# A change to a kernel

A Trainium2 kernel in Tile. Each change is traced through the code before it is run; then its result is given, and at the end why.

## The inputs

From the reference program:

~~~python
D_MODEL = 1024
BATCH = 1
SEQ = 512
DEPTH = 1
ATTN_HEADS = 8
KV_HEADS = 2
HEAD_DIM = 64
Q_PER_KV = ATTN_HEADS // KV_HEADS
ATTN_WIDTH = ATTN_HEADS * HEAD_DIM
KV_WIDTH = KV_HEADS * HEAD_DIM
SSM_WIDTH = D_MODEL - ATTN_WIDTH
SSM_GROUP = 16
SSM_GROUPS = SSM_WIDTH // SSM_GROUP
SSM_STATE = 64
CMP_BLOCK = 32
CMP_STRIDE = 16
CMP_HIDDEN = 256
SEL_BLOCK = 64
SEL_TOPN = 16
WINDOW = 512
Q_BLOCK = 128
FORCE_SCORE = 1.0e4
ROPE_THETA = 10000.0
FFN_DIM = 2816
CONV_WIDTH = 3
NORM_EPS = 1e-6
IN_WIDTH = ATTN_WIDTH + 6 * KV_WIDTH + 3 * ATTN_HEADS + SSM_WIDTH
_first_inputs = first_inputs
_narrow_inputs = first_inputs
DEPTH_2 = 2
N_MIXERS = 2
CONV_EXPAND = 2
CONV_WIDTH_2 = D_MODEL * CONV_EXPAND
CONV_K = 3
HEADS_PER_GROUP = D_MODEL // HEAD_DIM
DILATED_GROUPS = ((128, 1), (512, 4), (2048, 16))
N_GROUPS = len(DILATED_GROUPS)
ATTN_WIDTH_2 = HEADS_PER_GROUP * HEAD_DIM
QKV_COLS = N_GROUPS * 3 * ATTN_WIDTH_2
BLOCK = 128
N_BUCKETS = 32
MAX_DISTANCE = 2048
def setup_inputs(seed=0):
    out = dict(first_inputs(seed))
    for name, value in second_inputs(seed + 1).items():
        if name != "x":
            out[name + "_2"] = value
    return out
def setup_inputs(seed=0):
    import zlib
    import numpy as np
    out = dict(_drawn_inputs(seed))
    spreads = {}
    factors = {'lam_re': 6.098,
     'attn_norm_2': 7.107,
     'attn_q_gain_2': 8.0,
     'attn_k_gain_2': 8.0,
     'rel_bias_2': 4.01}
    for name, (base, spread) in spreads.items():
        noise = np.random.default_rng([zlib.crc32(name.encode()), seed]).standard_normal(out[name].shape)
        drawn = base * np.exp(spread * noise) if base else spread * noise
        out[name] = jnp.asarray(drawn.astype(out[name].dtype))
    for name, factor in factors.items():
        out[name] = (out[name] * factor).astype(out[name].dtype)
    return out
~~~

## The kernel

This version passes the check below. Parts that the changes do not touch are left out, as marked.

~~~python
import math
from contextlib import ExitStack
import numpy as np
import concourse.bass as bass
import concourse.tile as tile
from concourse import mybir
from concourse.masks import make_identity
F32 = mybir.dt.float32
F32R = mybir.dt.float32r
BF = mybir.dt.bfloat16
I32 = mybir.dt.int32
AF = mybir.ActivationFunctionType
OP = mybir.AluOpType
AX = mybir.AxisListType
PSUM = bass.MemoryType.PSUM
D = 1024
S = 512
# ... lines 18 to 25 left out
        self.tiles = tiles
# ... lines 27 to 30 left out
def build(tc, A, out, dump=None, stop=None):
    nc = tc.nc
    dma = nc.sync.dma_start
    V = nc.vector
    P = nc.gpsimd
    def act(o, i, fn=AF.Copy, **kw):
        return nc.scalar.activation(o, i, fn, **kw)
    mm = nc.tensor.matmul
    TS = V.tensor_scalar
# ... lines 40 to 42 left out
    with ExitStack() as top:
        cst = top.enter_context(tc.tile_pool(name="cst", bufs=1, reuse_waits="tile"))
        W = {}
        sml = top.enter_context(tc.tile_pool(name="sml", bufs=2, reuse_waits="tile"))
        acc = pst = pss = pso = None
        psum = top.enter_context(ExitStack())
        def divide(*bufs):
            nonlocal acc, pst, pss, pso
            psum.close()
            p = {}
            for n, b in zip(("acc", "pst", "pss", "pso"), bufs):
                p[n] = p[b] if isinstance(b, str) else psum.enter_context(tc.tile_pool(name=n, bufs=b, space=PSUM))
            acc, pst, pss, pso = p.values()
        divide(3, 2, 2, 1)
        dr = top.enter_context(tc.tile_pool(name="dr", bufs=1, space=bass.MemoryType.DRAM))
        def bank(pool):
            b = pool.tile([128, 512], F32, name="bank")
            return b
        def split(src, hi, lo, scale=None, eng=None):
            if scale is None:
                act(hi, src)
                (eng or V).tensor_tensor(lo, src, f(hi), op=OP.subtract)
            else:
                act(hi, src, AF.Copy, scale=scale)
                V.scalar_tensor_tensor(lo, src, scale, f(hi), op0=OP.mult, op1=OP.subtract)
        def wload(ap, k, c, gain=None, eng=None, part=None, step=None):
            pieces = []
            step = step or max(1, 1024 // c)
            for k0 in range(0, k, step) if part is None else [part * step]:
# ... lines 72 to 78 stand in the diff
                    split(raw[:, :n], hi[:, :n], lo[:, :n], eng=eng)
                else:
                    for q in range(kn):
                        sl = slice(q * c, (q + 1) * c)
                        split(raw[:, sl], hi[:, sl], lo[:, sl], scale=gain[:, k0 + q:k0 + q + 1])
                pieces.append((hi[:, :n].rearrange("p (k c) -> p k c", k=kn),
                               lo[:, :n].rearrange("p (k c) -> p k c", k=kn), k0, kn))
            return pieces
        def gemm_b(outs, xh, xl, w, parts=None):
            for n, h in parts or [(n, None) for n in range(len(w))]:
                wh, wl, k0, kn = w[n]
                tok = slice(0, S) if h is None else slice(h * 256, h * 256 + 256)
                for ps, j in outs:
                    i = 0
                    for a, b in ((wh, xh), (wh, xl), (wl, xh)):
                        for q in range(kn):
                            mm(ps[:, tok], a[:, q, j * 128:(j + 1) * 128], b[:, k0 + q, tok],
                               start=n == 0 and i == 0 and h != 1,
                               stop=n == len(w) - 1 and i == 3 * kn - 1, skip_group_check=h is not None)
                            i += 1
        def gemm_a(banks, xh, xl, w, first=True, last=True, base=0):
            for n, (wh, wl, k0, kn) in enumerate(w):
                for outs in banks:
                    i = 0
                    for a, b in ((xh, wh), (xh, wl), (xl, wh)):
                        for q in range(kn):
                            for o, (ps, tok) in enumerate(outs):
                                mm(ps, a[:, base + k0 + q, tok], b[:, q, :],
                                   start=first and n == 0 and i == 0 and o == 0,
                                   stop=last and n == len(w) - 1 and i == 3 * kn - 1, skip_group_check=True)
                            i += 1
# ... lines 110 to 119 left out
        def rsqrt(x, shape, tag, pool=sml):
# ... lines 121 to 130 left out
        def mean_rsqrt(ss, shape, tag, inv):
            ms = sml.tile(shape, F32, name="rs_m" + tag)
            V.tensor_scalar(ms, ss, inv, EPS, op0=OP.mult, op1=OP.add)
            return rsqrt(ms, shape, tag)
# ... lines 135 to 139 left out
        def load_x(residues=True):
            nonlocal x
            x = cst.tile([128, 4, D], F32, name="x")
            tiles = A["x"].rearrange("(m r) c -> r m c", r=4) if residues else A["x"].rearrange("(t p) c -> t p c", t=4)
# ... lines 144 to 161 left out
        xss = cst.tile([128, 2, 4, 4], F32, name="xss")
        def ada_rows(n0, n1, i0, pool, bufs, at):
            pb = bank(at)
            for i, n in ((i0, n0), (i0 + 1, n1)):
                for r in range(2):
                    raw = pool.tile([128, 1024], F32, name="adaw", bufs=bufs)
# ... lines 168 to 172 left out
        def ada_cols(s, ns, pc):
# ... lines 174 to 176 left out
            for i, n in enumerate(ns):
                which, part = divmod(n, 4)
                slot = (1, 0, 4, 3, 2, 5)[which]
                o = mods[:, slot * 8 + part * 2: slot * 8 + part * 2 + 2]
                V.tensor_add(o, pc[:, :2 * m].rearrange("p (h i) -> p i h", i=m)[:, i], bada[:, n * 2:n * 2 + 2])
                if which in (1, 4):
                    g = cols[:, 0 if which == 1 else 8:][:, part * 2:part * 2 + 2]
# ... lines 184 to 187 left out
            s = pool.tile([128, 256], F32, name="adas")
            V.tensor_copy(s, pb[:, :256])
            ada_cols(s, (n0, n1), pb[:, 256:])
        def ada(which):
            half = which in asum
            for pb in ada_rows(which * 4 + 2 * half, which * 4 + 2 * half + 1, 2 * half, b1p, 2, acc):
                pass
            if not half:
                asum[which] = sml.tile([128, 256], F32, name="asum", bufs=3)
                V.tensor_copy(asum[which], pb[:, :256])
            else:
                s = asum[which]
                V.tensor_tensor(s, s, pb[:, :256], op=OP.add)
                ada_cols(s, range(which * 4, which * 4 + 4), pb[:, 256:])
        asum = {}
        def gate_rows(slot, tiles):
            for h, g in enumerate(tiles):
                pb = bank(acc)
                for k in range(4):
                    c = slot * 8 + h * 4 + k
                    d = sml.tile([128, 128], F32, name="gdiag")
                    V.tensor_scalar(d, ident, mods[:, c:c + 1], None, op0=OP.mult)
                    mm(pb[:, k * 128:(k + 1) * 128], ones, d, start=k == 0, stop=k == 3, skip_group_check=True)
                act(g, pb)
        W["p"] = top.enter_context(tc.tile_pool(name="wp", bufs=3, reuse_waits="tile"))
        b1 = top.enter_context(ExitStack())
        b1p = b1.enter_context(tc.tile_pool(name="b1p", bufs=1, side="right"))
        csil = b1p.tile([128, 8, 35], F32, name="csil")
        V.memset(csil, 0.0)
# ... lines 217 to 240 stand in the diff
                rf = rs[:, 2:4]
            xn = []
            for q in range(2):
                t = b1p.tile([128, D], F32, name="adaw", bufs=2)
                V.tensor_scalar(t, x[:, 2 * g + q, :], rs[:, q:q + 1], None, op0=OP.mult)
                xn.append(t)
            return xn, rf
        def x_normed(pool):
            ss = sml.tile([128, 4], F32, name="nss1")
            for t in range(4):
                sq = pool.tile([128, D], BF, name="nsq1")
                act(sq, x[:, t, :], AF.Square, accum_out=ss[:, t:t + 1])
            rs = mean_rsqrt(ss, [128, 4], "n1", 1.0 / D)
            for t in range(4):
                if t % 2:
                    act(x[:, t, :], x[:, t, :], scale=rs[:, t:t + 1])
                else:
                    V.tensor_scalar(x[:, t, :], x[:, t, :], rs[:, t:t + 1], None, op0=OP.mult)
            return [[x[:, 2 * g + q, :] for q in range(2)] for g in range(2)]
        def norm_t(xh, xl, scale, bias, pool, first=False):
            def turned(g, kp, xn):
# ... lines 262 to 267 left out
                for a in range(2):
                    k = 2 * kp + a
                    src = pt[:, a * 256:(a + 1) * 256]
                    tok = slice(g * 256, (g + 1) * 256)
                    if bias is None:
                        act(xh[:, k, tok], src, AF.Copy, scale=scale[:, k:k + 1])
                        V.scalar_tensor_tensor(xl[:, k, tok], src, scale[:, k:k + 1],
                                               f(xh[:, k, tok]), op0=OP.mult, op1=OP.subtract)
                    else:
                        t = pool.tile([128, 256], F32, name="ntmp", bufs=4)
                        act(t, src, AF.Identity, scale=scale[:, k:k + 1], bias=bias[:, k:k + 1])
                        act(xh[:, k, tok], t)
                        (P if a else V).tensor_tensor(xl[:, k, tok], t, f(xh[:, k, tok]), op=OP.subtract)
# ... lines 281 to 288 left out
                    turned(g, kp, xn)
                rfs.append(rf)
            if twice:
                for g in range(2):
# ... lines 293 to 346 stand in the diff
            xh = ffp.tile([128, 8, S], F32R, name="xh")
            xl = ffp.tile([128, 8, S], F32R, name="xl")
            hh = ffp.tile([128, 11, S], F32R, name="hh")
            hl = ffp.tile([128, 11, S], F32R, name="hl")
            taps = ffp.tile([128, 44, 4], F32, name="taps")
            dma(taps, A["conv_taps"].rearrange("p (a b) -> p a b", a=44))
            gf = ffp.tile([128, D], F32, name="gf")
            dma(gf, bass.AP(tensor=A["normf_g"].tensor, offset=0, ap=[[0, 128], [1, D]]))
# ... lines 355 to 357 left out
            for half in range(2):
                for i in range(11):
                    j = half * 11 + i
                    if j == 0:
                        both = gemm_two(xh, xl, A["w_up"][0], A["w_up"][1])
                    if j < 2:
                        pbs = both[j]
                    else:
                        w = wload(A["w_up"][j], 8, 256)
                        pbs = [bank(acc), bank(acc)]
# ... lines 368 to 382 left out
        with ExitStack() as ph:
            cvp = ph.enter_context(tc.tile_pool(name="cvp", bufs=1, reuse_waits="tile"))
            tmp = ph.enter_context(tc.tile_pool(name="cvt", bufs=2, reuse_waits="tile"))
            xh = cvp.tile([128, 8, S], F32R, name="xh")
            xl = cvp.tile([128, 8, S], F32R, name="xl")
# ... lines 388 to 393 left out
            for half in range(2):
                for i in range(8):
# ... lines 396 to 411 left out
                    if j > 0:
                        wb = wload(A["conv_w_in"][2 * j + 1], 8, 256)
                        pb = bank(acc)
                        pz = bank(acc)
# ... lines 416 to 427 left out
def block1_mix(tc, nc, E):
    A, dr, sml, W, acc, pst, pss, pso = (E[k] for k in ("A", "dr", "sml", "W", "acc", "pst", "pss", "pso"))
    token_banks, proj_out, gate_rows, gains = (E[k] for k in ("token_banks", "proj_out", "gate_rows", "gains"))
    bank, split, wload, gemm_a, gemm_b = (E[k] for k in ("bank", "split", "wload", "gemm_a", "gemm_b"))
    mean_rsqrt, ident, ones, norm_t, mods = (E[k] for k in ("mean_rsqrt", "ident", "ones", "norm_t", "mods"))
    dma, V, P, act, mm, dmp, natural = (E[k] for k in ("dma", "V", "P", "act", "mm", "dmp", "natural"))
    ada, stop, cst, load_x = (E[k] for k in ("ada", "stop", "cst", "load_x"))
    transpose = nc.tensor.transpose
    TT = V.tensor_tensor
    STT = V.scalar_tensor_tensor
    TS = V.tensor_scalar
# ... lines 439 to 441 left out
    xh = xp.tile([128, 8, S], F32R, name="xh")
    xl = xp.tile([128, 8, S], F32R, name="xl")
# ... lines 444 to 450 left out
    tb = t5.enter_context(tc.tile_pool(name="s5t", bufs=1, side="right", reuse_waits="tile"))
# ... lines 452 to 470 left out
        for t, src in ((bin_, A["ssm_bc"][:, 0:512].rearrange("p (a g c) -> p a g c", a=2, g=16)),
                       (cc_, A["ssm_bc"][:, 512:1024].rearrange("p (a g c) -> p a g c", a=2, g=16)),
                       (dd, A["ssm_d"]), (e16, A["eye16"])):
# ... lines 474 to 476 left out
        dma(bass.AP(tensor=kd.tensor, offset=kd.offset, ap=[[240, 128], [240 * 128, 4], [1, 112]]),
            zt[:, None, :].to_broadcast([128, 4, 112]))
    for _ in E["ada_steps"](0, 4, n1p, 11, pst):
# ... lines 480 to 505 left out
    ap_ = ctx.enter_context(tc.tile_pool(name="at1", bufs=1, reuse_waits="tile"))
# ... lines 507 to 509 left out
    gate = ap_.tile([128, 4, 24], F32, name="gate")
# ... lines 511 to 517 left out
    at = cx.enter_context(tc.tile_pool(name="at2", bufs=1, reuse_waits="tile"))
# ... lines 519 to 529 left out
        TS(k, t, 1.4426950408889634, 12582912.0, op0=OP.mult, op1=OP.add)
# ... lines 531 to 536 left out
        TS(p, p, 1.0, None, op0=OP.add)
        TS(k.bitcast(I32), k, 8388608.0, 127.0 * 8388608.0, op0=OP.mult, op1=OP.add)
        TT(p, p, k, op=OP.mult)
# ... lines 540 to 543 left out
    TT(ls, lr, step, op=OP.mult)
    mag = exp_of(ls, 16)
    th, nk = small(), small()
    TT(th, li, step, op=OP.mult)
# ... lines 548 to 559 left out
    TT(cs, sh, sh, op=OP.mult)
# ... lines 561 to 573 left out
        TT(a1, ar, brb, op=OP.mult)
        TT(a2, ai, bib, op=OP.mult)
        TT(orr, a1, a2, op=OP.subtract)
# ... lines 577 to 591 left out
    for _ in range(3):
        nr, ni, nm = small(), small(), small()
        cmul(nr[:, :, None], ni[:, :, None], ur[:, :, None], ui[:, :, None], ur, ui, [128, 16, 1])
        TT(nm, m8, m8, op=OP.mult)
# ... lines 596 to 605 left out
    TT(t1, lr, lr, op=OP.mult)
    TT(t2, li, li, op=OP.mult)
    TT(den, t1, t2, op=OP.add)
    V.reciprocal(den, den)
    TS(nre, pr[:, :, 1], -1.0, None, op0=OP.add)
    TT(t1, nre, lr, op=OP.mult)
    TT(t2, pi[:, :, 1], li, op=OP.mult)
    TT(fr, t1, t2, op=OP.add)
    TT(fr, fr, den, op=OP.mult)
    TT(t1, pi[:, :, 1], lr, op=OP.mult)
    TT(t2, nre, li, op=OP.mult)
    TT(fi, t1, t2, op=OP.subtract)
    TT(fi, fi, den, op=OP.mult)
# ... lines 619 to 647 left out
        pr_ = pr[:, g, :, None].to_broadcast([128, 4, 9, 16])
# ... lines 649 to 687 left out
        TT(dst_l, pt, f(dst_h), op=OP.subtract)
# ... lines 689 to 698 left out
        pbs = [bank(acc), bank(acc)]
        gemm_a(token_banks(pbs, natural), xh, xl, w)
        for b, pb in enumerate(pbs):
# ... lines 702 to 716 left out
        pbs = [bank(acc), bank(acc)]
        gemm_a(token_banks(pbs, natural), xh, xl, w)
        for b, pb in enumerate(pbs):
# ... lines 720 to 733 left out
    bt = sx.enter_context(tc.tile_pool(name="bt2", bufs=1, side="right", reuse_waits="tile"))
# ... lines 735 to 741 left out
        s2 = bt.tile([128, 4, 64], F32, name="s2")
# ... lines 743 to 752 left out
        TT(s2, vi, ei, op=OP.mult)
        TT(sx_[:, 1], vi, er, op=OP.mult)
        TT(s4, vr, ei, op=OP.mult)
# ... lines 756 to 775 left out
        s2 = bt.tile([128, 4, 64], F32, name="s2")
        s3 = bt.tile([128, 4, 64], F32, name="s3")
        s4 = bt.tile([128, 4, 64], F32, name="s4")
        TT(s1, zr, er, op=OP.mult)
        P.tensor_tensor(s2, zi, ei, op=OP.mult)
        TT(s3, zi, er, op=OP.mult)
        P.tensor_tensor(s4, zr, ei, op=OP.mult)
# ... lines 783 to 788 left out
        py = bank(pss)
# ... lines 790 to 810 left out
            w1 = E["b1p"].tile([128, 1024], F32, name="adaw", bufs=2)
# ... lines 812 to 862 left out
        pbs = [bank(acc), bank(acc)]
        gemm_a(token_banks(pbs, natural), xh, xl, w)
        for b, pb in enumerate(pbs):
# ... lines 866 to 878 left out
    halves = {"efhijlmn"[i]: (lambda i=i: ada(2 + i // 2)) for i in range(8)}
# ... lines 880 to 897 left out
    at = ctx.enter_context(tc.tile_pool(name="at3", bufs=2, reuse_waits="tile"))
# ... lines 899 to 902 left out
    xh = xp.tile([128, 8, S], F32R, name="xh")
    xl = xp.tile([128, 8, S], F32R, name="xl")
# ... lines 905 to 907 left out
    gl = ctx.enter_context(tc.tile_pool(name="gl", bufs=1, side="right", reuse_waits="tile"))
# ... lines 909 to 915 left out
    TS(bg, bg, 0.5, None, op0=OP.mult)
    TS(gate, gate, 1.0, 0.5, op0=OP.add, op1=OP.mult)
    def attend(i):
# ... lines 919 to 952 left out
        def scores(kvh, br):
            prs = []
            sm_ = at.tile([128, 2, 4], F32, name="asm", bufs=3)
            for hl in range(4):
                h = kvh * 4 + hl
                ps = bank(pss)
# ... lines 959 to 964 left out
                act(p[:, :n], p[:, :n], AF.Exp, scale=-1.0, bias=sm_[:, 0, hl:hl + 1],
                    accum_out=sm_[:, 1, hl:hl + 1])
            return prs, sm_
        def products(kvh, br, prs, sm_):
# ... lines 969 to 973 left out
            for j in range(i + 1):
# ... lines 975 to 978 left out
                ptt = at.tile([128, 2, 256], F32, name="ptt", bufs=3)
# ... lines 980 to 989 left out
        sq = at.tile([128, 4, 128], F32, name="osq", bufs=1)
# ... lines 991 to 1001 left out
    def glu():
        for c in range(2):
            w = wload(A["w_glu"][c], 4, 256)
            pbs = [bank(acc), bank(acc)]
            gemm_b([(pbs[0], 0), (pbs[1], 1)], xh[:, 4:8], xl[:, 4:8], w)
            for q in range(2):
                j = 2 * c + q
                tt = gl.tile([128, S], F32, name="gt", bufs=1)
                act(tt, pbs[q], AF.Tanh, scale=0.5, bias=bg[:, j:j + 1])
# ... lines 1011 to 1014 left out
        sq = gl.tile([128, S], F32, name="ysq")
        for j in range(4):
            t = work() if j else sq
            act(t, yns[j], AF.Square)
            if j:
                P.tensor_tensor(sq, sq, t, op=OP.add)
        pq = bank(pst)
        for t in range(4):
            mm(pq[:, t:t + 1], sq[:, natural(t)], ones[:, 0:1], start=t == 0, stop=True, skip_group_check=True)
        V.tensor_copy(ssq[:, 1], pq[:, 0:4])
        for j in range(4):
            split(yns[j], xh[:, 4 + j, :], xl[:, 4 + j, :], eng=P)
    yns = []
    gt1 = [gl.tile([128, 512], F32, name=f"gt1{h}") for h in range(2)]
# ... lines 1029 to 1038 stand in the diff
    for o in ORDER2:
        todo[o]()
    dmp("mixh", f(xh))
    dmp("mixl", f(xl))
    if stop != "mix":
# ... lines 1044 to 1046 left out
def gelu(V, P, act, src, a, b):
    act(a, src, AF.Copy, scale=0.5)
    act(b, src, AF.Square)
    V.tensor_scalar(b, b, 2 * 0.044715, 2.0, op0=OP.mult, op1=OP.add)
    P.tensor_tensor(b, b, a, op=OP.mult)
    act(b, b, AF.Tanh, scale=math.sqrt(2 / math.pi))
    V.scalar_tensor_tensor(a, b, 1.0, a, op0=OP.add, op1=OP.mult)
    return a
def block2_attn(tc, nc, E):
    A, dr, sml, W, acc, pst, pss, pso = (E[k] for k in ("A", "dr", "sml", "W", "acc", "pst", "pss", "pso"))
    token_banks, proj_out = E["token_banks"], E["proj_out"]
    bank, split, wload, gemm_a, gemm_b = (E[k] for k in ("bank", "split", "wload", "gemm_a", "gemm_b"))
    mean_rsqrt, ident, ones, norm_t, cols, x = (E[k] for k in ("mean_rsqrt", "ident", "ones", "norm_t", "cols", "x"))
    dma, V, P, act, mm, dmp, natural = (E[k] for k in ("dma", "V", "P", "act", "mm", "dmp", "natural"))
    out, stop = E["out"], E["stop"]
    transpose = nc.tensor.transpose
    TT, STT, TS = V.tensor_tensor, V.scalar_tensor_tensor, V.tensor_scalar
# ... lines 1064 to 1067 left out
    with ExitStack() as ph:
        pp = ph.enter_context(tc.tile_pool(name="a2", bufs=1, reuse_waits="tile"))
        yh = pp.tile([128, 8, S], F32R, name="yh")
        yl = Planes([None] * 8)
        xh = pp.tile([128, 8, S], F32R, name="xh")
        xl = pp.tile([128, 8, S], F32R, name="xl")
        with tc.tile_pool(name="n4", bufs=1, reuse_waits="tile") as n4:
            norm_t(xh, xl, cols[:, 24:32], None, n4)
        E["b1"].close()
        at = ph.enter_context(tc.tile_pool(name="a2t", bufs=1, reuse_waits="tile"))
        gains = pp.tile([128, 6], F32, name="qkg")
        dma(gains, A["qk_gain"])
        TS(gains[:, 0:3], gains[:, 0:3], -0.125, None, op0=OP.mult)
        kbh = [pp.tile([128, 4, 2, 128], F32R, name=f"kbh{i}") for i in range(2)]
        kbl = [pp.tile([128, 4, 2, 128], F32R, name=f"kbl{i}") for i in range(2)]
        for t in kbh + kbl:
            P.memset(f(t), 0.0)
        md = dr.tile([512, 4], F32, name="md")
        wd = dr.tile([512, 2], F32, name="wd")
        v0 = None
        gz = [None] * 8
        for p in range(8):
            def gate_out(pz):
# ... lines 1091 to 1113 stand in the diff
                gemm_b([(pbs[0], 0), (pbs[1], 1)], xh, xl, w)
                v0 = at.tile([128, 4, 256], F32, name="v0", bufs=2)
                for q, pb in enumerate(pbs):
                    vt = at.tile([128, S], F32, name="ptt", bufs=3)
                    act(irm(vt), rim(pb))
                    pt = bank(pst)
                    for i in range(4):
                        transpose(pt[:, i * 128:(i + 1) * 128], vt[:, i * 128:(i + 1) * 128], ident)
                    act(v0[:, :, q * 128:q * 128 + 128], pt.rearrange("p (i c) -> p i c", i=4))
                if p > 0:
                    wz = wload(A["w_z"][p // 2], 8, 256)
# ... lines 1125 to 1158 stand in the diff
                qh = at.tile([128, S], F32R, name="qh", bufs=2)
                ql = at.tile([128, S], F32R, name="ql", bufs=2)
                gq = gains[:, g:g + 1]
                act(qh, pq, AF.Copy, scale=gq)
                STT(ql, pq, gq, f(qh), op0=OP.mult, op1=OP.subtract)
                pk = bank(pst)
                for t in range(4):
                    transpose(pk[:, t * 128:(t + 1) * 128] if g else irm(pk)[:, t], qn[:, t, 128:256], ident)
                pk3 = pk.rearrange("p (t k) -> p t k", t=4)
                for h in range(2):
                    s = slice(h * 64, h * 64 + 64)
                    gk = gains[s, 3 + g:4 + g]
                    act(kbh[kb][s, :, h, :], pk3[s], AF.Copy, scale=gk)
                    STT(kbl[kb][s, :, h, :], pk3[s], gk, f(kbh[kb][s, :, h, :]), op0=OP.mult, op1=OP.subtract)
                passes = ((qh, kbh[kb]), (qh, kbl[kb]), (ql, kbh[kb]))
                if g == 0:
                    for i in range(4):
                        ps = bank(pss)
                        j0 = max(i - 1, 0)
                        nk = i + 1 - j0
                        for n, (a, b) in enumerate(passes):
# ... lines 1180 to 1182 left out
                        for h in range(2):
# ... lines 1184 to 1188 left out
                            act(o, o, AF.Exp, scale=-1.0, bias=stat[:, 0, 0, i, h:h + 1],
                                accum_out=stat[:, 0, 1, i, h:h + 1])
                else:
                    for rr in range(2):
                        ps = bank(pss)
# ... lines 1194 to 1197 left out
                        for r in range(2):
                            for h in range(2):
# ... lines 1200 to 1204 left out
                                act(o, o, AF.Exp, scale=-1.0, bias=stat[:, g, 0, t, h:h + 1],
                                    accum_out=stat[:, g, 1, t, h:h + 1])
# ... lines 1207 to 1215 left out
            wg = at.tile([128, 3, 4, 2], F32, name="wg", bufs=2)
# ... lines 1217 to 1221 left out
            for g in range(3):
                TT(wg[:, g], negm, neg[g], op=OP.subtract)
            act(wg, wg, AF.Exp)
            for g in range(3):
                TT(den[:, g], wg[:, g], sm[g], op=OP.mult)
# ... lines 1227 to 1229 left out
            for g in range(3):
                TT(wg[:, g], wg[:, g], den[:, 0], op=OP.mult)
            dma(wd.rearrange("(p r) h -> p (r h)", r=4), wg[:, 0].rearrange("p r h -> p (r h)"))
            w0 = at.tile([128, 4, 2], F32, name="w0", bufs=2)
            for r in range(4):
                dma(w0[32 * r:32 * r + 32], wd.rearrange("(i m r) h -> r m i h", i=4, r=4)[r])
# ... lines 1236 to 1248 stand in the diff
                    for r in range(2):
                        for h in range(2):
                            t = 2 * rr + r
                            mm(po[h * 64:h * 64 + 64, natural(t)],
                               v12[:, t, (g - 1) * 128 + h * 64:(g - 1) * 128 + h * 64 + 64],
                               ptt[:, (r * 2 + h) * 128:(r * 2 + h + 1) * 128],
                               start=False, stop=False, skip_group_check=True)
            for h in range(2):
                for i in range(4):
                    b0, nk = (0, 1) if i == 0 else (2 * i - 1, 2)
                    o = P0[:, h * 7 + b0:h * 7 + b0 + nk, :]
                    TS(o, o, w0[:, i, h:h + 1], None, op0=OP.mult)
            vv = v0[:, :, (p % 2) * 128:(p % 2) * 128 + 128]
            for j in range(4):
# ... lines 1263 to 1269 left out
                ptt = at.tile([128, 512], F32, name="ptt", bufs=3)
                act(ptt[:, :nq * 256], pt[:, :nq * 256])
                for h in range(2):
                    mm(po.rearrange("p (r i m) -> p i r m", r=4, i=4)[h * 64:h * 64 + 64, j:j + nq], vv[:, j, h * 64:h * 64 + 64],
                       ptt[:, h * nq * 128:(h + 1) * nq * 128].rearrange("p (i r m) -> p i r m", i=nq, r=4),
                       start=False, stop=j == 3, skip_group_check=True)
            y = at.tile([128, S], F32, name="ptt", bufs=3)
            TT(y, po, gz[p], op=OP.mult)
# ... lines 1278 to 1288 stand in the diff
    a = {k: np.asarray(v) for k, v in inp.items()}
    A = {}
    def colmaj(v):
        return v.reshape(-1, 128).T
    def chunks(w, c):
        K, N = w.shape
        return w.reshape(K // 128, 128, N // c, c).transpose(2, 1, 0, 3).reshape(N // c, 128, -1)
    A["x"] = a["x"][0]
    A["norm_cols"] = np.concatenate([colmaj(a[k].reshape(-1)) for k in
                                     ("norm1_g", "norm2_g", "conv_norm_2", "attn_norm_2")], 1)
    A["b_ada"] = a["b_ada"].reshape(-1)
    A["b_ada_cols"] = colmaj(a["b_ada"].reshape(-1))
    A["c_cols"] = colmaj(a["c"].reshape(-1))
    A["w_ada"] = chunks(a["w_ada"][0], 256)
    w = a["w_in"][0]
    q, kc, vc, ks, vs, kw, vw, zg, zs = np.split(w, [512, 640, 768, 896, 1024, 1152, 1280, 1304], axis=1)
    perm = np.arange(512).reshape(4, 8, 16).transpose(0, 2, 1).reshape(-1)
    A["w_in_s"] = chunks(zs[:, perm], 512)
    A["w_in_a"] = chunks(np.concatenate([kc, ks, vc, vs, q], 1), 256)
    A["w_in_g"] = chunks(np.concatenate([kw, vw, zg], 1), 280)[0]
    lam = [a[k].reshape(16, 2, 64).transpose(1, 2, 0).reshape(128, 16) for k in ("lam_re", "lam_im")]
# ... lines 1310 to 1320 left out
    tb = np.concatenate([co, co, -si, si], 1).astype(f32)
    A["rope"] = tb.reshape(4, 128, 128).transpose(1, 0, 2).reshape(128, 512)
    A["pe"] = np.stack([a[k].reshape(16, 128).T for k in ("pe_k", "pe_v")])
    A["w_c1"] = np.stack([a[k][0].reshape(16, 128, 256).transpose(1, 0, 2).reshape(128, 4096)
                          for k in ("w_ck1", "w_cv1")])
    w2 = [a[k][0].reshape(2, 128, 64).transpose(1, 0, 2) for k in ("w_ck2", "w_cv2")]
    w2 = [np.concatenate([v, v], 2) for v in w2]
    A["w_c2"] = np.stack(w2, 1).reshape(128, 512)
# ... lines 1329 to 1335 left out
    A["cmp_mask"] = np.stack([np.where(ok, 0.0, BIG), np.where(ok, 1.0, 0.0)], 2).astype(f32).reshape(128, 256)
    A["w_glu"] = chunks(a["w_glu"][0][perm][:, perm], 256)
    A["b_glu_cols"] = colmaj(a["b_glu"].reshape(-1)[perm])
    A["mix_gain"] = np.concatenate([colmaj(a["attn_norm_g"].reshape(-1)), colmaj(a["ssm_norm_g"].reshape(-1)[perm])], 1)
    A["w_o"] = chunks(np.concatenate([a["w_o"][0][:512], a["w_o"][0][512:][perm]], 0), 256)
    wu = a["w_up"][0]
    ua, uv = wu[:, :FFN].reshape(D, 22, 128), wu[:, FFN:].reshape(D, 22, 128)
# ... lines 1343 to 1358 stand in the diff
    A["qk_gain"] = np.concatenate([np.tile(qg.T, (2, 1)), np.tile(kg.T, (2, 1))], 1)
    rb = a["rel_bias_2"]
    def bucket(dist):
        d = np.maximum(dist, 1).astype(f32)
        big = 16 + (np.log(d / f32(16)) / f32(math.log(2048 / 16)) * f32(16)).astype(np.int32)
# ... lines 1364 to 1366 left out
    at = 4 * (p % 32) + p // 32
# ... lines 1368 to 1374 left out
    rows = []
    for pr in range(8):
        parts = []
        for g, (ok, b) in enumerate(((ok0, b0), (ok1, b1), (ok2, b2))):
            for h in range(2):
# ... lines 1380 to 1386 stand in the diff
    from concourse.bass_utils import run_bass_kernel_spmd as _run
    nc = _bacc.Bacc("TRN2", target_bir_lowering=False, num_devices=1)
    A = pack(inputs)
    arrays, aps = {}, {}
    for k, v in A.items():
        arrays[f"in_{k}_dram"] = v
        aps[k] = nc.dram_tensor(f"in_{k}_dram", v.shape, mybir.dt.from_np(v.dtype), kind="ExternalInput").ap()
    out = nc.dram_tensor("out_0_dram", (S, D), F32, kind="ExternalOutput").ap()
# ... lines 1395 to 1397 left out
    return r.results[0]["out_0_dram"].reshape(1, S, D)
~~~

## The check

Each version is built for the chip and then run in the instruction-level simulator with its race detector on. The run must end, and the outputs must be finite and agree with the reference within bounds. A version can fail by a data race, a semaphore race, a deadlock, NaN or inf, wrong values, a read of memory that it has not written, or a refusal by the build. The simulator fills memory that was never written with NaN and refuses most reads of bytes that still belong to an earlier tile. Tile gives a tile its slot at its first write; tiles of one tag take their slots in the order in which the code first writes them, while other ready work may be reordered; a deadlock over slots is found when the kernel is built.

## Change 1, to the kernel above

~~~diff
--- before.py
+++ after.py
@@ -72,7 +72,10 @@
                 kn = min(step, k - k0)
                 n = kn * c
                 raw = W["p"].tile([128, 1024], F32, name="raw")
-                dma(raw[:, :n], ap[:, k0 * c:k0 * c + n])
+                if len(ap.shape) == 3:
+                    dma(raw[:, :n].rearrange("p (k c) -> p k c", k=kn), ap[:, k0:k0 + kn, :])
+                else:
+                    dma(raw[:, :n], ap[:, k0 * c:k0 * c + n])
                 hi = W["p"].tile([128, 1024], F32R, name="whi")
                 lo = W["p"].tile([128, 1024], F32R, name="wlo")
                 if gain is None:
@@ -217,24 +220,25 @@
         act(csil[:, :, 3], cc, AF.Silu)
         pick = b1p.tile([128, 4], F32, name="pick")
         V.tensor_reduce(pick, ident.rearrange("p (q c) -> p c q", q=4)[:, 0:4], axis=AX.X, op=OP.add)
-        def square_sums(tiles, c, n):
+        def square_sums(tiles, c0, cw, i, n):
             for t in range(tiles.start, tiles.stop):
-                sq = sml.tile([128, 256], BF, name="nsq")
-                act(sq, x[:, t, c * 256:(c + 1) * 256], AF.Square, accum_out=xss[:, n, t, c:c + 1])
+                sq = sml.tile([128, 512], BF, name="nsq", bufs=1)[:, :cw]
+                act(sq, x[:, t, c0:c0 + cw], AF.Square, accum_out=xss[:, n, t, i:i + 1])
+        parts = [4]
         ahead = []
         def scaled(g, twice=False):
             tl = slice(2 * g, 2 * g + 2)
             rf = None
             if not twice:
                 ss = sml.tile([128, 2], F32, name="nss")
-                V.tensor_reduce(ss, xss[:, 0, tl], axis=AX.X, op=OP.add)
+                V.tensor_reduce(ss, xss[:, 0, tl, :parts[0]], axis=AX.X, op=OP.add)
                 rs = mean_rsqrt(ss, [128, 2], "n", 1.0 / D)
             else:
                 ss = sml.tile([128, 4], F32, name="nss2")
                 s2, m = ss[:, 0:2], ss[:, 2:4]
-                V.tensor_reduce(m, xss[:, 0, tl], axis=AX.X, op=OP.add)
+                V.tensor_reduce(m, xss[:, 0, tl, :parts[0]], axis=AX.X, op=OP.add)
                 V.tensor_scalar(m, m, 1.0 / D, EPS, op0=OP.mult, op1=OP.add)
-                V.tensor_reduce(s2, xss[:, 1, tl], axis=AX.X, op=OP.add)
+                V.tensor_reduce(s2, xss[:, 1, tl, :parts[0]], axis=AX.X, op=OP.add)
                 V.tensor_scalar(s2, s2, 1.0 / D, None, op0=OP.mult)
                 V.scalar_tensor_tensor(s2, m, EPS, s2, op0=OP.mult, op1=OP.add)
                 rs = rsqrt(ss, [128, 4], "m")
@@ -293,54 +297,67 @@
                     for q in range(2):
                         t = x[:, 2 * g + q, :]
                         P.tensor_scalar(t, t, rfs[g][:, q:q + 1], None, op0=OP.mult)
-        def residual(ps, tiles, c, gate, last, gain=None, rs=None):
-            o = x[:, tiles, c * 256:(c + 1) * 256]
-            src = ps.rearrange("p (t c) -> p t c", t=2)
+        def residual(ps, tiles, c0, cw, i, gate, last, gain=None, rs=None):
+            o = x[:, tiles, c0:c0 + cw]
+            nt = tiles.stop - tiles.start
+            src = ps.rearrange("p (t c) -> p t c", t=nt)
             if gate is None:
                 V.tensor_add(o, src, o)
             else:
-                t = sml.tile([128, 2, 256], F32, name="rtmp", bufs=1)
-                gc = gate[c // 2][:, c % 2 * 256:c % 2 * 256 + 256]
+                t = sml.tile([128, 512], F32, name="rtmp", bufs=1).rearrange("p (t c) -> p t c", t=nt)
+                gc = gate[c0 // 512][:, c0 % 512:c0 % 512 + cw]
                 if rs is None:
-                    V.tensor_tensor(t, src, gc[:, None, :].to_broadcast([128, 2, 256]), op=OP.mult)
+                    V.tensor_tensor(t, src, gc[:, None, :].to_broadcast([128, nt, cw]), op=OP.mult)
                 else:
-                    for q in range(2):
+                    for q in range(nt):
                         k = q if rs.shape[1] == 2 else tiles.start + q
                         V.scalar_tensor_tensor(t[:, q], src[:, q], rs[:, k:k + 1], gc, op0=OP.mult, op1=OP.mult)
-                (V if c == 3 and last else P).tensor_tensor(o, o, t, op=OP.add)
+                (V if last and c0 + cw == D else P).tensor_tensor(o, o, t, op=OP.add)
             if last:
-                square_sums(tiles, c, 0)
+                square_sums(tiles, c0, cw, i, 0)
                 if gain is not None:
-                    V.tensor_tensor(o, o, gain[:, None, c * 256:(c + 1) * 256].to_broadcast([128, 2, 256]), op=OP.mult)
-                    square_sums(tiles, c, 1)
+                    V.tensor_tensor(o, o, gain[:, None, c0:c0 + cw].to_broadcast([128, nt, cw]), op=OP.mult)
+                    square_sums(tiles, c0, cw, i, 1)
         def natural(t):
             return slice(t * 128, (t + 1) * 128)
         def token_banks(banks, tok):
             return [pb and [(pb[:, q * 256:(q + 1) * 256], tok(2 * b + q)) for q in range(2)]
                     for b, pb in enumerate(banks)]
-        def proj_out(xh, xl, wname, k0, k, gate, gains=None, done=None, last=True, gain=None, rs=None, halves=(0, 1)):
-            for c in range(4):
-                pb = [bank(acc) if b in halves else None for b in range(2)]
-                w = wload(A[wname][c][:, k0 * 256:(k0 + k) * 256], k, 256, None if gains is None else gains[:, k0:])
-                tb = [t for b, t in enumerate(token_banks(pb, natural)) if b in halves]
-                if c == 3 and last:
+        def proj_out(xh, xl, wname, k0, k, gate, gains=None, done=None, last=True, gain=None, rs=None, halves=(0, 1),
+                     wide=True):
+            last_wide = wide and done is None and last
+            cols_ = [(0, 512), (512, 256), (768, 256)] if last_wide else [(0, 512), (512, 512)] if wide else \
+                [(c * 256, 256) for c in range(4)]
+            if last:
+                parts[0] = len(cols_)
+            for i, (c0, cw) in enumerate(cols_):
+                nt = 512 // cw
+                tiles = [slice(t, t + nt) for b in halves for t in range(2 * b, 2 * b + 2, nt)]
+                pb = [bank(acc) for t in tiles]
+                tb = [[(p_[:, q * cw:(q + 1) * cw], natural(t.start + q)) for q in range(nt)] for p_, t in zip(pb, tiles)]
+                if wide:
+                    ap = A[wname][c0 // 512].rearrange("p (k c) -> p k c", c=512)[:, k0:k0 + k, c0 % 512:c0 % 512 + cw]
+                else:
+                    ap = A[wname][i][:, k0 * 256:(k0 + k) * 256]
+                w = wload(ap, k, cw, None if gains is None else gains[:, k0:])
+                if c0 + cw == D and last and not done:
                     for t in tb:
                         gemm_a([t], xh, xl, w)
                 else:
                     gemm_a(tb, xh, xl, w)
-                for b in halves:
+                for p_, t in zip(pb, tiles):
                     if done is not None:
-                        done(pb[b], b, c)
+                        done(p_, t.start, c0)
                         continue
-                    residual(pb[b], slice(2 * b, 2 * b + 2), c, gate, last, gain, rs)
-                    if c == 3 and last and b == 0 and len(halves) == 2:
+                    residual(p_, t, c0, cw, i, gate, last, gain, rs)
+                    if c0 + cw == D and last and t.start == 0 and len(halves) == 2:
                         ahead.append((scaled(0, gain is not None), gain is not None))
         gains = b1p.tile([128, 8], F32, name="ogain")
         block1_mix(tc, nc, locals())
         if stop in ("norm1", "win", "s5", "mix", "wo"):
             return
         dmp("x1", x)
-        divide(4, 4, "acc", "acc")
+        divide(8, "acc", "acc", "acc")
         with ExitStack() as ph:
             ffp = ph.enter_context(tc.tile_pool(name="ffp", bufs=1, reuse_waits="tile"))
             tmp = ph.enter_context(tc.tile_pool(name="fft", bufs=2, reuse_waits="tile"))
@@ -1029,10 +1046,10 @@
     def out_s():
         gate_rows(4, gt1)
         ry = mean_rsqrt(ssq[:, 1], [128, 4], "o", 0.25 / 512)
-        proj_out(xh[:, 4:8], xl[:, 4:8], "w_o", 4, 4, gt1, gains, rs=ry, last=False)
+        proj_out(xh[:, 4:8], xl[:, 4:8], "w_o", 4, 4, gt1, gains, rs=ry, last=False, wide=False)
     def out_a(b):
         rs = mean_rsqrt(ssq[:, 0, 2 * b:2 * b + 2], [128, 2], "o2", 1.0 / 512)
-        proj_out(xh, xl, "w_o", 0, 4, gt1, gains, rs=rs, halves=(b,))
+        proj_out(xh, xl, "w_o", 0, 4, gt1, gains, rs=rs, halves=(b,), wide=False)
     todo = {"G": glu, "w": out_s, "x": lambda: out_a(0)}
     todo.update({"0123"[i]: (lambda i=i: attend(i)) for i in range(4)})
     todo.update(halves)
@@ -1091,23 +1108,32 @@
                 for q in range(2):
                     gz[p + q] = pp.tile([128, S], F32, name=f"yl{p + q}")
                     act(gz[p + q], pz[q], AF.Silu)
-            def values_out(pbs, o):
-                for b, pb in enumerate(pbs):
-                    act(o[:, 2 * b:2 * b + 2, :], pb.rearrange("p (t c) -> p t c", t=2))
+            def rows(c):
+                pbs = [bank(acc) for _ in range(4)]
+                w = wload(A["w_pair"][2 * p + c], 8, 512)
+                gemm_a([[(pb, natural(t))] for t, pb in enumerate(pbs)], xh, xl, w)
+                o = at.tile([128, 4, 512 if c else 256], F32, name=f"qn{c}")
+                n = 8 if c else 4
+                ss = at.tile([128, 4, 8], F32, name="qss", bufs=2)[:, :, :n]
+                for b in range(2):
+                    for t in (2 * b, 2 * b + 1):
+                        if c == 0:
+                            act(v12[:, t], pbs[t][:, 0:256])
+                        act(o[:, t], pbs[t] if c else pbs[t][:, 256:512])
+                        sq = at.tile([128, 512], F32, name="sq")[:, :64 * n]
+                        act(sq, o[:, t], AF.Square)
+                        V.tensor_reduce(ss[:, t], sq.rearrange("p (a d) -> p a d", d=64), axis=AX.X, op=OP.add)
+                    rs = mean_rsqrt(ss[:, 2 * b:2 * b + 2], [128, 2, n], f"q{c}", 1.0 / 64)
+                    for t in range(2):
+                        v = o[:, 2 * b + t].rearrange("p (a d) -> p a d", d=64)
+                        TT(v, v, rs[:, t, :, None].to_broadcast([128, n, 64]), op=OP.mult)
+                return o
             v12 = at.tile([128, 4, 256], F32, name="v12", bufs=2)
             if p == 0:
                 wz = wload(A["w_z"][0], 8, 256, eng=P)
-                w = wload(A["w_v12"][0], 8, 256, eng=P)
                 pz = [bank(acc), bank(acc)]
-                oz = [(pz[0], 0), (pz[1], 1)]
-                pbs = [bank(acc), bank(acc)]
-                tb = token_banks(pbs, natural)
-                gemm_b(oz, xh, xl, wz, [(0, 0), (1, 0)])
-                gemm_a([tb[0]], xh, xl, w)
-                gemm_b(oz, xh, xl, wz, [(0, 1), (1, 1)])
-                gemm_a([tb[1]], xh, xl, w)
+                gemm_b([(pz[0], 0), (pz[1], 1)], xh, xl, wz, [(0, 0), (1, 0), (0, 1), (1, 1)])
                 gate_out(pz)
-                values_out(pbs, v12)
             if p % 2 == 0:
                 w = wload(A["w_v0"][p // 2], 8, 256)
                 pbs = [bank(acc), bank(acc)]
@@ -1125,34 +1151,19 @@
                     pz = [bank(acc), bank(acc)]
                     gemm_b([(pz[0], 0), (pz[1], 1)], xh, xl, wz)
                     gate_out(pz)
-            if p > 0:
-                w = wload(A["w_v12"][p], 8, 256)
-                pbs = [bank(acc), bank(acc)]
-                gemm_a(token_banks(pbs, natural), xh, xl, w)
-                values_out(pbs, v12)
             P0 = at.tile([128, 14, 128], F32, name="P0", bufs=2)
             P12 = [None, at.tile([128, 4, 2, 128], F32, name="P1"), at.tile([128, 4, 2, 128], F32, name="P2")]
             stat = at.tile([128, 3, 2, 4, 2], F32, name="stat", bufs=2)
             bias = at.tile([128, 1024], F32, name="bias")
             dma(bias, A["bias"][p])
             P.tensor_scalar(bias, bias, -1.0, None, op0=OP.mult)
+            qn_ = [rows(0), None, None]
             for g in range(3):
                 kb = (p * 3 + g) % 2
-                w = wload(A["w_qk"][p * 3 + g], 8, 256)
-                qn = at.tile([128, 4, 256], F32, name="qn", bufs=1)
-                ss = at.tile([128, 4, 4], F32, name="qss", bufs=2)
-                pbs = [bank(acc), bank(acc)]
-                gemm_a(token_banks(pbs, natural), xh, xl, w)
-                for b, pb in enumerate(pbs):
-                    sq = at.tile([128, 8, 64], F32, name="sq")
-                    act(sq, pb.rearrange("p (a d) -> p a d", d=64), AF.Square)
-                    V.tensor_reduce(ss[:, 2 * b:2 * b + 2, :].rearrange("p t a -> p (t a)"), sq, axis=AX.X, op=OP.add)
-                rs = mean_rsqrt(ss, [128, 4, 4], "q", 1.0 / 64)
-                for b in range(2):
-                    TT(qn[:, 2 * b:2 * b + 2].rearrange("p t (a d) -> p (t a) d", d=64),
-                       pbs[b].rearrange("p (a d) -> p a d", d=64),
-                       rs[:, 2 * b:2 * b + 2, :].rearrange("p t a -> p (t a)")[:, :, None].to_broadcast([128, 8, 64]),
-                       op=OP.mult)
+                if g == 1:
+                    both = rows(1)
+                    qn_[1:] = [both[:, :, 0:256], both[:, :, 256:512]]
+                qn = qn_[g]
                 pq = bank(pst)
                 for t in range(4):
                     transpose(pq[:, t * 128:(t + 1) * 128] if g else irm(pq)[:, t], qn[:, t, 0:128], ident)
@@ -1236,13 +1247,14 @@
             po = bank(pso)
             V.memset(po, 0.0)
             for g in (1, 2):
+                pw = P12[g].rearrange("p t h k -> p (t h) k")
+                P.tensor_tensor(pw, pw, wg[:, g].rearrange("p t h -> p (t h)")[:, :, None].to_broadcast([128, 8, 128]), op=OP.mult)
                 for rr in range(2):
                     pt = bank(pst)
                     for r in range(2):
                         for h in range(2):
                             t = 2 * rr + r
                             pr_ = P12[g][:, t, h, :]
-                            TS(pr_, pr_, wg[:, g, t, h:h + 1], None, op0=OP.mult)
                             transpose(pt[:, (r * 2 + h) * 128:(r * 2 + h + 1) * 128], pr_, ident)
                     ptt = at.tile([128, 512], F32, name="ptt", bufs=3)
                     act(ptt, pt)
@@ -1278,11 +1290,11 @@
             yl.tiles[p] = pp.tile([128, S], F32R, name=f"yl{p}")
             split(y, yh[:, p, :], yl.tiles[p])
         proj_out(yh, yl, "attn_w_out", 0, 7, None, last=False)
-        def done(pb, b, c):
-            tag, bufs = (("ptt", 3), ("qh", 2), ("ql", 2), ("ptt", 3), ("sq", 1), ("qh", 2), ("ql", 2), ("ptt", 3))[2 * c + b]
-            o = at.tile([128, 512], F32, name=tag, bufs=bufs).rearrange("p (t c) -> p t c", t=2)
-            TT(o, pb.rearrange("p (t c) -> p t c", t=2), x[:, 2 * b:2 * b + 2, c * 256:(c + 1) * 256], op=OP.add)
-            dma(out.rearrange("(p t) c -> p t c", p=128)[:, 2 * b:2 * b + 2, c * 256:(c + 1) * 256], o)
+        def done(pb, t, c0):
+            tag, bufs = (("ptt", 3), ("qh", 2), ("ql", 2), ("ptt", 3), ("sq", 1), ("qh", 2), ("ql", 2), ("ptt", 3))[c0 // 128 + t]
+            o = at.tile([128, 512], F32, name=tag, bufs=bufs)
+            TT(o, pb, x[:, t, c0:c0 + 512], op=OP.add)
+            dma(out.rearrange("(p t) c -> p t c", p=128)[:, t, c0:c0 + 512], o)
         proj_out(yh[:, 7:8], Planes(yl.tiles[7:]), "attn_w_out", 7, 1, None, done=done)
 def pack(inp):
     f32 = np.float32
@@ -1343,16 +1355,16 @@
     A["w_up"] = chunks(np.stack([ua, uv], 2).reshape(D, -1), 256)
     tp = np.concatenate([a["conv_w"][0], a["conv_b"]], 0)
     A["conv_taps"] = tp.reshape(4, 44, 128).transpose(2, 1, 0).reshape(128, 176)
-    A["w_down"] = chunks(a["w_down"][0], 256)
+    A["w_down"] = chunks(a["w_down"][0], 512)
     A["normf_g"] = a["normf_g"]
     wi = a["conv_w_in_2"][0].reshape(D, 4, 16, 128)
     A["conv_w_in"] = chunks(wi[:, [1, 2, 0, 3]].transpose(0, 2, 1, 3).reshape(D, -1), 256)
     A["conv_taps_2"] = a["conv_w_2"][0].reshape(3, 16, 128).transpose(2, 1, 0).reshape(128, 48)
-    A["conv_w_out"] = chunks(a["conv_w_out_2"][0], 256)
+    A["conv_w_out"] = chunks(a["conv_w_out_2"][0], 512)
     wa = a["attn_w_in_2"][0]
     qkv = wa[:, :9216].reshape(D, 3, 3, 8, 128)
-    A["w_qk"] = chunks(qkv[:, :, 0:2].transpose(0, 3, 1, 2, 4).reshape(D, -1), 256)
-    A["w_v12"] = chunks(qkv[:, 1:3, 2].transpose(0, 2, 1, 3).reshape(D, -1), 256)
+    order = ((1, 2), (2, 2), (0, 0), (0, 1), (1, 0), (1, 1), (2, 0), (2, 1))
+    A["w_pair"] = chunks(np.stack([qkv[:, g, i] for g, i in order], 2).reshape(D, -1), 512)
     A["w_v0"] = chunks(qkv[:, 0, 2].reshape(D, -1), 256)
     A["w_z"] = chunks(wa[:, 9216:], 256)
     qg, kg = a["attn_q_gain_2"][0], a["attn_k_gain_2"][0]
@@ -1380,7 +1392,7 @@
                 parts.append(np.where(ok, rb[:, g * 16 + 2 * pr + h][b], neg))
         rows.append(np.concatenate(parts, 1))
     A["bias"] = np.stack(rows).astype(f32)
-    A["attn_w_out"] = chunks(a["attn_w_out_2"][0], 256)
+    A["attn_w_out"] = chunks(a["attn_w_out_2"][0], 512)
     return {k: np.ascontiguousarray(v) for k, v in A.items()}
 def kernel(**inputs):
     import concourse.bacc as _bacc
~~~

### Trace

1. The diff in order.
 - `wload`: a 3-D weight AP now loads into a rearranged `raw`.
 - `square_sums`: takes `c0, cw, i`; `nsq` becomes one 512-wide bf16 slot; `parts[0]` bounds the reductions over `xss`.
 - `residual`: general `nt`, `cw`.
 - `proj_out`: `wide` columns of 512, with 256-wide last columns.
 - `divide(8, "acc", "acc", "acc")`: one PSUM pool of eight banks.
 - `out_s`, `out_a`: `wide=False`.
 - `rows(c)` replaces `values_out` and the per-`g` query/key product; new tags `qn0`, `qn1`; `sq` and `qss` reshaped.
 - `P12` is scaled on GpSimd in one operation per `g`.
 - `done`: takes single token tiles.
 - `pack`: 512-wide `w_down`, `conv_w_out`, `attn_w_out`; new `w_pair`.

2. Does the 3-D load address the right weights? `chunks(..., 512)` gives rows of k*512 elements; `[:, k0:k0 + k, c0 % 512:c0 % 512 + cw]` takes k slices. In `wload`, c=512 gives step 2 and n=1024; c=256 gives step 4 and n=1024. Both fill `raw` exactly, and the last dimension is contiguous. The `wide=False` path keeps 2-D APs of the unchanged 256-wide `w_o`. Addressing closes.

3. Can the weight slots deadlock? `wp` has three slots per tag. A 512-wide load of k=8 has four pieces, and k=11 would have six. In `gemm_a(tb, ...)` the outer loop is over pieces, so piece 0 is finished for all four banks before piece 1, and its slot can go to piece 3. The bank-by-bank form needs all pieces until the second bank; it runs only for a last column with `last and not done`, which is `(768, 256)`: k=11 gives 4+4+3, three pieces for three slots. With `done` set, the joint form is taken. This closes.

4. Do the sums of squares agree? For a final wide projection `parts[0]=3`, and i=0, 1, 2 are written for every token tile: four tiles of one at c0=0, then two pairs at 512 and two at 768. `scaled` reduces `:3`. For `out_a`, four columns and `parts[0]=4`. `ahead` is appended at t.start==0 in the last column, after `square_sums` for that pair. The `done` call sets 2, with no later use. No unwritten element of `xss` enters a sum.

5. Are the residual shapes right? nt=1, cw=512 and nt=2, cw=256 both fill a 512-column bank; gate index `c0 // 512` with offset 0 or 256 stays inside each [128,512] gate. `rs.shape[1] == 2` occurs only with `wide=False`, where nt=2 as before. GpSimd adds `o` and `t`, both SBUF.

6. Is `w_pair` in the right order? The stack has shape D, pair, 8, 128. Chunk 2p holds v1, v2, q0, k0; chunk 2p+1 holds q1, k1, q2, k2. `rows(0)` puts columns 0:256 into `v12` and 256:512 into `qn0`; `rows(1)` is cut at 256. For t=0, 1 with b=0, `ss` is written before `mean_rsqrt` reads `2 * b:2 * b + 2`, and `v` takes `rs[:, t]`. Values match.

7. Does the single PSUM pool hold? At most four projection banks start together. Slots come from the free pool. The first `gemm_b` at p=0 walks halves (0,0),(1,0),(0,1),(1,1): the start flag appears once per bank, on half 0. The Trainium skill's PSUM page says that clears the bank's bits, so half 1 overwrites at first and then adds. This closes.

8. The scaling of `P12`: `wg[:, g]` is finished by `TT(wg[:, g], wg[:, g], den[:, 0], ...)` before; t and h flatten in the same order in both operands; SBUF only, legal for GpSimd. `done` maps `c0 // 128 + t` to 0..7 and covers all rows and both column halves. Both close.

9. Space in the attention phase, where tags grow. The old `qn` was 4096 bytes; now `qn0` is 4096 and `qn1` is 4·512·4 = 8192, in a `bufs=1` pool, so growth is 8192 bytes. Printed tags per partition:
 - `a2`: `yh`, `xh`, `xl` 3·16384; `yl0`..`yl7` 16384; `kbh`, `kbl` 16384. Sum 81920.
 - `a2t`: `v12` 8192, `v0` 8192, `ptt` 6144, `P0` 14336, `P1` and `P2` 8192, `bias` 4096, `qh` and `ql` 8192, `qn0` 4096, `qn1` 8192, `sq` 2048. Sum 71680.
 - `wp`: 3·(4096·3) = 36864, entered on `top`.
 - `x` in `cst`: at least 16384.
 Together 206848.

10. `sml` is also on `top`: `rtmp` 2048, `nsq` 1024, `asum` 3·1024, `gdiag` 2·512, making 7168. The total is 214016. `ident` and `ones` are used 128 wide, about 512 each, raising it to about 215040, before `xss`, `mods`, statistics and small tags.

11. What is the limit? The Trainium skill's SBUF page gives 224 KiB less 16 KiB for descriptor scratch, about 208 KiB, or 212992 bytes. The total exceeds this by at least 1024 bytes from certain tags, and about 2 KiB with the constants. Before the change it was 8192 less, about 206.8 thousand bytes, which fits; so the sum is consistent with the passing version.

12. Is anything counted that has already been freed? `n4` ends before `a2t` opens, and `E["b1"].close()` releases `b1p`; neither is in the sum. `cst`, `sml` and `wp` belong to `top`, and `a2` is open through the phase. `yl.tiles[p]` shares tag `yl{p}` with `gz`, counted once. The lines left out could reassign `W["p"]`, but a pool on `top` would remain.

13. Forecast: the weight order, slot rotation, partial sums and PSUM sharing hold in the printed lines. The fault met first is the added 8 KiB of `qn1`, which takes the attention pools past the usable SBUF, so the build would refuse for lack of space. The margin is small and the exact limit is the remaining doubt.

Verdict before the run: the build refuses it (chance of passing: 32 in 100).

### Result

The version was refused by the build.

~~~text
ValueError: Not enough space for pool "a2t" with 71.375 kb per partition, max_allocated=0 in MemoryType.SB. There was 63.34375 kb per partition left
  Pool allocated at kernel.py:1094
  line 1408, in kernel: build(tc, aps, out)
  line 43, in build: with ExitStack() as top:
~~~

## Trying a fix

Steps 9 to 11 found this fault. The message puts `a2t` at 71.375 kb against 63.34375 kb left, so 8224 bytes are missing. The added `qn1` brings 8192 and the wider `qss` 128. Single slots for `v12`, `v0` and `qss` free 4096 + 4096 + 128 bytes.

~~~diff
--- before.py
+++ after.py
@@ -1115,5 +1115,5 @@
                 o = at.tile([128, 4, 512 if c else 256], F32, name=f"qn{c}")
                 n = 8 if c else 4
-                ss = at.tile([128, 4, 8], F32, name="qss", bufs=2)[:, :, :n]
+                ss = at.tile([128, 4, 8], F32, name="qss", bufs=1)[:, :, :n]
                 for b in range(2):
                     for t in (2 * b, 2 * b + 1):
@@ -1129,5 +1129,5 @@
                         TT(v, v, rs[:, t, :, None].to_broadcast([128, n, 64]), op=OP.mult)
                 return o
-            v12 = at.tile([128, 4, 256], F32, name="v12", bufs=2)
+            v12 = at.tile([128, 4, 256], F32, name="v12", bufs=1)
             if p == 0:
                 wz = wload(A["w_z"][0], 8, 256, eng=P)
@@ -1139,5 +1139,5 @@
                 pbs = [bank(acc), bank(acc)]
                 gemm_b([(pbs[0], 0), (pbs[1], 1)], xh, xl, w)
-                v0 = at.tile([128, 4, 256], F32, name="v0", bufs=2)
+                v0 = at.tile([128, 4, 256], F32, name="v0", bufs=1)
                 for q, pb in enumerate(pbs):
                     vt = at.tile([128, S], F32, name="ptt", bufs=3)
~~~

The pool falls by 8320 bytes to 63.25 kb, 96 bytes below the space left. Each new `v12`, `v0` or `qss` is first written after the code's last use of the previous one, `v0` serving two values of `p`, so one slot cannot deadlock. The margin is thin, and the refusal may have hidden a value or PSUM fault in the new projections, but the trace found those parts sound. Chance of passing: 77 in 100.

The patched version passed the check.

The run confirms that the build accepts the pools and that the projections agree with the reference; the patched version was not run on a chip. The patch cures the fault and keeps the whole change. It gives up overlap: the next `v12`, `v0` or `qss` waits for the last use of its predecessor. By the arithmetic all three hunks are needed, since `v12` and `v0` alone free 8192 bytes, 32 too few. One slot of `P0` would free 7168, too little alone.

## Why change 1 failed

The rule comes from the message: a pool must fit in what the pools still open leave. Each distinct name that an f-string makes is a tag of its own, with its own slots. Before the change one `qn` of 4096 bytes served every `g`, and `qss` had half its width, so the pool stayed just inside the space.

On a chip. The build refuses this version, so no program exists and nothing reaches a chip.

The trace in hindsight. The forecast before the first run was right. Step 9 decided it by finding the extra bytes of `qn1`; steps 10 and 11 added the residents of `sml` and compared the sum with 212992.

Step 9 is false in "so growth is 8192 bytes": `qss` adds 128, so the growth of `a2t` is 8320. Step 2 is false in "Both fill `raw` exactly": with k=11 the last piece holds 512 elements at c=512, or 768 at c=256.

Steps 9 to 11 gave lower bounds, since tags are left out: the pool asks for 73088 bytes, against 71680 summed. The refusal settles the doubt over the margin: the shortfall is 8224, not about 2 KiB. The patched version passed, so no second fault that the check can see lay behind the refusal.

To carry over. When a change adds a tag, splits one tile name by an f-string or widens a tile, count the slots of each resulting tag at its largest size, and sum them with every pool still open at that point, including scratch tags of long-lived pools. In a kernel this full, a bound from the printed tags can decide the fit even when some lines are missing.
